# Trunk with feed-forward, convolution and differential attention over 520 token columns

A Trainium2 kernel in raw Bass, and a series of changes to it. Each change is traced through the code, then its result is given.

The kernel runs a list of phases over 512 sequence columns and 8 sample columns. In each phase the sync engine loads weight chunks into `raw`, Scalar rounds them to `w_hi`, Vector forms the remainder `w_lo`, the tensor engine multiplies into PSUM, and Vector drains the sums, in several phases through `scaled`, which multiplies them by `rstd`. Sequence attention has 32 steps: Vector's `maxima` writes the negated row maxima to `nmx`, Scalar's `exps` writes `pr` and the row sums `lsum`, and Vector's `combine` joins the two halves into `at_n` for the transposes. Between these steps the samples' 16 cache pages pass through five `K_SLOTS` and `kprod` into `s_dec`, and one `Exp` into `p_dec` turns the sample scores into weights. Counting semaphores order the engines and the DMAs, and `link` makes Vector wait for its own earlier instruction.

## The inputs

The reference program's inputs, by name, type and shape:

~~~text
x_prompt: float32 [1, 512, 1024]
x_sample: float32 [8, 1, 1024]
state_conv: float32 [1, 8, 30, 1024]
cache_k: float32 [20, 128, 8, 128]
cache_v: float32 [20, 128, 8, 128]
page_table: int32 [8, 2]
norm_ffn: float32 [2, 2, 1024]
ffn_w_in: float32 [2, 2, 1024, 5632]
ffn_w_out: float32 [2, 2, 2816, 1024]
norm_mix: float32 [2, 1024]
conv_w_in: float32 [1, 1024, 2048]
conv_b_in: float32 [1, 2048]
conv_dw: float32 [1, 31, 1024]
conv_dw_b: float32 [1, 1024]
conv_ln_g: float32 [1, 1024]
conv_ln_b: float32 [1, 1024]
conv_w_out: float32 [1, 1024, 1024]
conv_b_out: float32 [1, 1024]
kv_norm: float32 [1024]
w_kv: float32 [1024, 2048]
w_q: float32 [1, 1024, 1024]
lambda_q1: float32 [1, 64]
lambda_k1: float32 [1, 64]
lambda_q2: float32 [1, 64]
lambda_k2: float32 [1, 64]
subln_g: float32 [1, 128]
w_o: float32 [1, 1024, 1024]
norm_final: float32 [1024]
~~~

## The kernel

This version passes the check below. Parts that the changes do not touch are left out, as marked.

~~~python
import math
from contextlib import ExitStack
import numpy as np
import concourse.bass as bass
from concourse import mybir
from concourse.alu_op_type import AluOpType as ALU
F32 = mybir.dt.float32
F32R = mybir.dt.float32r
BF16 = mybir.dt.bfloat16
I32 = mybir.dt.int32
ACT = mybir.ActivationFunctionType
AX = mybir.AxisListType
P = 128
D = 1024
KD = D // P
SEQ = 512
NS = 8
T = SEQ + NS
HALF = T // 2
FF = 2816
KF = FF // P
HEADS = 8
HD = 64
CW = 31
PAST = 256
PAGE = 128
NPG = PAST // PAGE
NPOOL = NS * NPG * 5 // 4
EPS = 1e-6
SCALE = HD ** -0.5
LAM_INIT = 0.8 - 0.6 * math.exp(-0.3 * 1)
KW = KF // 2
MIX = KF - KD
NEG = -1.0e30
VEC = {}
# ... lines 36 to 40 left out
NVEC = _at
C_ID, C_ROT, C_MASK, C_PAIR, C_EVEN, C_ODD = 0, P, 2 * P, 3 * P, 3 * P + HD, 3 * P + HD + 1
NCST = C_ODD + 1
DVE_TAPS, PE_TAPS = 20, 11
LAST_TAPS = (18, 13)
class Phase:
    def __init__(self, kind, tiles, chunks, per, weights, j=0):
        self.kind, self.tiles, self.chunks, self.per, self.weights, self.j = kind, tiles, chunks, per, weights, j
        self.groups = chunks // 4
        self.chunk0 = self.unit0 = self.pair0 = self.h0 = self.set = self.next = None
def plan(w_in, w_out, c_in, c_out, w_kv, w_q, w_o):
    def pair(w, half):
        v = w.rearrange("(k p) (a m c) -> a p m k c", p=P, a=2, c=P)
        return lambda g, c: v[(c % 2) ^ half, :, 2 * g + c // 2, :, :]
    def down(w):
        v = w.rearrange("(f k p) (m c) -> f p m k c", f=2, p=P, c=P)
        return lambda g, c: v[c % 2, :, 2 * g + c // 2, :, :]
    def square(w):
        v = w.rearrange("(k p) (m c) -> p m k c", p=P, c=P)
        return lambda g, c: v[:, 4 * g + c, :, :]
    def ffn(j):
        return [Phase("up", KD, 2 * KF, 1, pair(w_in[j // 2, j % 2], 0), j),
                Phase("down", KW, 2 * KD, 2, down(w_out[j // 2, j % 2]), j)]
# ... lines 64 to 81 left out
def trunk(nc, xT, vec_d, cst_d, rope_d, lam_d, stateT, state, cache_k, cache_v, pages, w_in, w_out, c_in, c_out,
          w_kv, w_q, w_o, y_d, conv_d, new_state_d, k_d, v_d, vs_d):
    q_dram = nc.dram_tensor("q_dram", (NS, D), F32, kind="Internal").ap()
    phases = plan(w_in, w_out, c_in, c_out, w_kv, w_q, w_o)
    KIND = {}
# ... lines 87 to 89 left out
    with ExitStack() as ctx:
        def sb(name, shape, dt=F32):
            return ctx.enter_context(nc.sbuf_tensor(name, shape, dt))
        def sem(name):
            return ctx.enter_context(nc.semaphore(name))
        cursor = [-(-nc.sbuf_base // 32) * 32]
        top = cursor[0]
        def place(name, shape, dt=F32, at=None):
            size = int(np.prod(shape[1:])) * (2 if dt == BF16 else 4)
            if at is None:
                at = cursor[0]
                cursor[0] += -(-size // 32) * 32
            where[name] = (at, at + -(-size // 32) * 32)
            return nc.alloc_sbuf_tensor_at(name, shape, dt, offset=at)
# ... lines 104 to 114 left out
        sq = place("sq", [P, 2, T])
        t_gate = place("t_gate", [P, 2, T])
        t_act = place("t_act", [P, 2, T])
        t_out = place("t_out", [P, 2, T])
        vec = place("vec", [P, NVEC])
        cst = place("cst", [P, NCST])
        ones_d = place("ones_d", [P, P])
        ident_b = place("ident_b", [P, P], BF16)
        mask_b = place("mask_b", [P, P], BF16)
        v_s = place("v_s", [P, HEADS, NS])
        neglam = place("neglam", [P, 1])
        pairco = place("pairco", [P, 1])
        sub_g = place("sub_g", [P, 1])
        lam_s = place("lam_s", [1, 8])
        pages_s = place("pages_s", [1, NS * NPG], I32)
        nmx = place("nmx", [P, 2, 2])
        lsum = place("lsum", [P, 2, 2])
        rl = place("rl", [P, 2, 2])
        mx_s = place("mx_s", [P, 4])
        var = place("var", [P, 6])
        inv = place("inv", [P, 6])
        minus_half = place("minus_half", [P, 6])
        assert cursor[0] <= nc.sbuf_usable_end, cursor[0]
        sb("fence", [P, (cursor[0] - top) // 4])
        XG, HH, HL = where["xg_hi"][0], where["h_hi"][0], where["h_lo"][0]
        room = MIX * T * 4
        def over(base, size, items):
            made, at = [], base
            for name, shape in items:
                made.append(place(name, shape, at=at))
                at = where[name][1]
            assert at <= base + size, (items, at - base - size)
            return made
        lam_row, lam_prod = over(HH, room, [("lam_row", [1, 4, HD]), ("lam_prod", [1, 2, HD])])
# ... lines 149 to 165 left out
        K_SLOTS = [page[:, i, :] for i in range(4)] + [page_4[:, :]]
        V_SLOTS = K_SLOTS + [qb[:, 0, :]]
        ps_all = ctx.enter_context(nc.psum_tensor("ps_all", [P, 8, 512], F32))
# ... lines 169 to 171 left out
        ps_rot = ps_all[:, 6:8, 0:HALF]
        def halves(ap):
            return ap.rearrange("p (a b) -> p a b", a=2)
        raw_full = [sem(f"raw_full{s}") for s in range(4)]
# ... lines 176 to 250 left out
        N_IN = 16 * 3
        N_KV_OUT = 16 * (2 * KD + 1)
        N_OUT = 16 * (KD + 2)
# ... lines 254 to 267 left out
        def wait_then_address(engine, semaphore, value):
            engine.wait_ge(semaphore, value)
            if not isinstance(value, int):
                engine.wait_ge(inputs, N_IN)
        def coming(ph, g, c):
            if c < 2:
                return ph, g, c + 2
            if isinstance(g, int) and g == ph.groups - 1:
                return (ph.next, 0, c - 2) if ph.next else None
            return ph, g + 1, c - 2
        def col(name, i):
            at = VEC[name] + i
            return vec[:, at:at + 1] if isinstance(at, int) else vec[:, bass.ds(at, 1)]
        def at(tensor, m):
            return tensor[:, m, :] if isinstance(m, int) else tensor[:, bass.ds(m, 1), :].rearrange("p a t -> p (a t)")
        def gain(s, k):
            name, i = (("ffn", 0), ("mix", 0), ("ffn", 1), ("kv", 0), ("ffn", 2), ("mix", 1), ("ffn", 3))[s]
            return col(name, KD * i + k)
        SET_AFTER = {("down", 0): 1, ("conv_out", 0): 2, ("down", 1): 3, ("down", 2): 5, ("o", 0): 6, ("down", 3): None}
        SUMS_BEFORE = {("down", 0): KD, ("conv_out", 0): 2 * KD, ("down", 1): 3 * KD, ("down", 2): 4 * KD,
                       ("o", 0): 5 * KD, ("down", 3): 6 * KD}
        MID_DVE = 10
# ... lines 290 to 292 left out
        STEPS = HEADS * (SEQ // P)
        SCORES_AT = NS * NPG + 7
        TURN_AT = SCORES_AT + 4
        BLOCKS = tuple(s * HALF + at for s in range(2) for at in (0, P, HALF - P))
        def shares(m):
            return LAST_TAPS if isinstance(m, int) and m == KD - 1 else (DVE_TAPS, PE_TAPS)
        def diagonal(m, i):
            return diag[:, (m + i // PE_TAPS) % 2 if isinstance(m, int) else m, i % PE_TAPS, :]
        def fresh(ph):
            return ph.kind in ("up", "conv_in", "k", "q") and not (ph.kind == "up" and ph.j == 2)
        @block.sync
        def _(sp):
            def load_chunk(ph, g, c):
                n = ph.chunk0 + 4 * g + c
                if not (isinstance(n, int) and n < 4):
                    wait_then_address(sp, weights_ready, n - 3)
                dst = raw[:, c, 0:ph.tiles * P].rearrange("p (k c) -> p k c", c=P)
                sp.dma_start(dst, ph.weights(g, c)).then_inc(raw_full[c], 16)
            def page_of(i, cache):
                pg = sp.value_load(pages_s[0:1, i:i + 1], min_val=0, max_val=NPOOL - 1)
                return cache[bass.ds(pg, 1), :, :].rearrange("a t f -> (a t) f")
            def load_page(i):
                if i >= len(K_SLOTS):
                    sp.wait_ge(kprod_done, i - len(K_SLOTS) + 1)
                s = i % len(K_SLOTS)
                sp.dma_start(K_SLOTS[s], page_of(i, cache_k)).then_inc(k_page_full[s], 16)
            def load_q(b):
                if b >= 2:
                    sp.wait_ge(kprod_done, NPG * (b - 1))
                sp.dma_start(qb[:, b % 2, :], q_dram[b:b + 1, :].broadcast_to([P, D])).then_inc(qb_full[b % 2], 16)
            def load_v_page(i):
                if i == 0:
                    sp.wait_ge(kprod_done, NS * NPG)
                if i >= len(V_SLOTS):
                    sp.wait_ge(v_page_used, i - len(V_SLOTS) + 1)
                s = i % len(V_SLOTS)
                sp.dma_start(V_SLOTS[s], page_of(i, cache_v)).then_inc(v_page_full[s], 16)
# ... lines 330 to 367 left out
        def _(pe):
            def chunk(ph, g, c, between=(), tiles=None, halves=(0, 1)):
                n = ph.chunk0 + 4 * g + c
                u = ph.unit0 + (4 * g + c if ph.per == 1 else 2 * g + c // 2)
# ... lines 372 to 374 left out
                if part == 0 and not (isinstance(u, int) and u < 2):
                    pe.wait_ge(drained, u - 1)
                opening = isinstance(g, int) and g == 0 and c < ph.per and ph.kind != "v"
                for k in tiles or range(ph.tiles):
# ... lines 379 to 398 left out
            def mean(m, src, out):
                for s in range(2):
                    mm = nc.tensor.matmul(out[:, s, :], ones_d[:, :], src[:, s * HALF:(s + 1) * HALF],
                                          start=m == 0, stop=m == KD - 1)
                return mm
# ... lines 404 to 414 left out
            def conv_mean(m):
                pe.wait_ge(conv_done, m + 1)
                return mean(m, conv[:, m, :], ps_rot)
# ... lines 418 to 441 left out
            def spread(made):
                pe.wait_ge(inv_made, made)
                for i, b in enumerate(BLOCKS):
                    half, at_b = divmod(b, HALF)
                    mm = nc.tensor.matmul(ps_stat[:, half, at_b:at_b + P], inv[:, i:i + 1].broadcast_to([P, P]),
                                          cst[:, C_ID:C_ID + P], start=True, stop=True)
                mm.then_inc(spread_done, 1)
            def rotate(r, u):
                pe.wait_ge(drained, u + 1)
                if r >= 1:
                    pe.wait_ge(sin_done, r)
                for s in range(2):
                    mm = nc.tensor.matmul(ps_rot[:, s, :], cst[:, C_ROT:C_ROT + P],
                                          t_gate[:, r % 2, s * HALF:(s + 1) * HALF], start=True, stop=True)
                mm.then_inc(rot_done, 1)
# ... lines 457 to 479 left out
            def turn_a(s):
                pe.wait_ge(a_done, s + 1)
                if s >= 2:
                    pe.wait_ge(aT_copied, s - 1)
                for k in range(s % (SEQ // P) + 1):
                    mm = nc.tensor.transpose(ps_all[:, 4 + s % 2, k * P:(k + 1) * P],
                                             at_n[:, s % 2, k * P:(k + 1) * P], cst[:, C_ID:C_ID + P])
                mm.then_inc(aT_done, 1)
# ... lines 488 to 497 left out
            def head_stat(h):
                pe.wait_ge(o_squared, h + 1)
                if h:
                    pe.wait_ge(o_normed, h)
                for t in range(SEQ // P):
                    mm = nc.tensor.matmul(ps_all[:, 7, t:t + 1], sq[:, 0, t * P:(t + 1) * P], ones_d[:, 0:1], start=True, stop=True)
                mm.then_inc(o_stat, 1)
            def head_spread(h):
                pe.wait_ge(o_inv, h + 1)
                for t in range(SEQ // P):
                    mm = nc.tensor.matmul(ps_all[:, 7, t * P:(t + 1) * P], inv[:, t:t + 1].broadcast_to([P, P]),
                                          cst[:, C_ID:C_ID + P], start=True, stop=True)
                mm.then_inc(o_spread, 1)
            def turn_q():
                for h in range(HEADS):
                    mm = nc.tensor.transpose(ps_all[0:NS, 4 + h // 4, h % 4 * P:(h % 4 + 1) * P], qT[:, h, SEQ:T],
                                             cst[:, C_ID:C_ID + P])
                mm.then_inc(q_turned, 1)
# ... lines 516 to 540 left out
            def attention():
# ... lines 542 to 585 left out
                nc.tensor.matmul(ps_all[:, 4, 0:HD], inv[0:HD, 0:1].broadcast_to([HD, P]), cst[0:HD, C_ID:C_ID + HD],
                                 start=True, stop=True).then_inc(d_spread, 1)
                chunk(o, 0, 0, tiles=range(KD // 2, KD), halves=(0,))
                chunk(o, 0, 1, halves=(0,))
# ... lines 590 to 643 left out
        def _(act):
            def round_hi(ph, g, c):
                n = ph.chunk0 + 4 * g + c
                act.wait_ge(raw_full[c], 16 * (ph.chunk0 // 4 + g + 1))
                if not (isinstance(n, int) and n < 2):
                    act.wait_ge(chunk_used, n - 1)
                w = ph.tiles * P
                nc.scalar.activation(w_hi[:, c % 2, 0:w], raw[:, c, 0:w], ACT.Copy).then_inc(hi_made, 1)
            def ahead(ph, g, c):
                to = coming(ph, g, c)
                if to:
                    round_hi(*to)
            def x_hi(s, m):
                nc.scalar.activation(xg_hi[:, m, :], x[:, m, :], ACT.Copy, scale=gain(s, m)).then_inc(xg_hi_made, 1)
            act.wait_ge(vec_in, 16)
            round_hi(phases[0], 0, 0)
# ... lines 660 to 672 left out
            act.wait_ge(lam_step, 2)
            nc.scalar.activation(lam_s[0:1, 2:4], lam_s[0:1, 0:2], ACT.Exp).then_inc(lam_step, 1)
            act.dma_start(new_state_d, state[:, 1:CW - 1, :]).then_inc(out_done, 16)
            def up(ph):
                def body(g):
                    for q in range(2):
                        u, p = ph.unit0 + 4 * g + 2 * q, ph.pair0 + 2 * g + q
                        ahead(ph, g, 2 * q)
                        act.wait_ge(drained, u + 1)
                        nc.scalar.activation(t_act[:, q, :], t_gate[:, q, :], ACT.Silu).then_inc(act_done, 1)
                        ahead(ph, g, 2 * q + 1)
                        wait_then_address(act, drained, u + 2)
                        if isinstance(g, int) and g == 0 and q == 0 and ph.j in (1, 2):
                            if ph.j == 1:
# ... lines 687 to 691 left out
            def residual(ph):
                key = (ph.kind, ph.j)
                sums = SUMS_BEFORE[key]
                def body(g):
                    for c in range(4):
                        ahead(ph, g, c)
                        if c % ph.per == ph.per - 1:
                            m = (4 * g + c) if ph.per == 1 else 2 * g + c // 2
                            act.wait_ge(summed, sums + m - 1)
                            wait_then_address(act, drained, ph.unit0 + m + 1)
                            if SET_AFTER[key] is not None:
                                nc.scalar.activation(at(xg_hi, m), at(x, m), ACT.Copy, scale=gain(SET_AFTER[key], m)
# ... lines 704 to 707 left out
            def conv_in(ph):
                def sigmoid(g, q):
                    wait_then_address(act, drained, ph.unit0 + 4 * g + 2 * q + 1)
                    nc.scalar.activation(t_act[:, q, :], t_gate[:, q, :], ACT.Sigmoid, bias=col("b_in", KD + 2 * g + q)
                                         ).then_inc(act_done, 1)
                def diagonals(m, slot, first, count):
                    v, _ = shares(m)
                    for i in range(first, first + count):
                        nc.scalar.activation(diagonal(slot, i), cst[:, C_ID:C_ID + P], ACT.Copy,
                                             scale=col("dw", KD * (v + i) + m)).then_inc(diag_made, 1)
                def body(g):
                    for q in range(2):
# ... lines 720 to 748 left out
                for m in range(KD):
                    act.wait_ge(ln_scaled, m + 1)
                    nc.scalar.activation(t_act[:, m % 2, :], t_gate[:, m % 2, :], ACT.Silu, scale=col("ln_g", m),
                                         bias=col("ln_b", m)).then_inc(ln_done, 1)
                    act.wait_ge(ln_done, m + 1)
                    nc.scalar.activation(h_hi[:, MIX + m, :], t_act[:, m % 2, :], ACT.Copy).then_inc(h_hi_made, 1)
# ... lines 755 to 766 left out
            def store_v(m):
                act.wait_ge(v_turned, m + 1)
                nc.scalar.activation(v_tok[:, m, :], ps_all[:, 6, :], ACT.Copy).then_inc(v_copied, 1)
                act.wait_ge(v_copied, m + 1)
                act.dma_start(v_d[:, m * P:(m + 1) * P].rearrange("(t p) c -> p t c", p=P),
                              v_tok[:, m, :].rearrange("p (t c) -> p t c", c=P)).then_inc(kv_out, 16)
# ... lines 773 to 777 left out
                            store_v(4 * g + c - 1)
                act.wait_ge(chunk_used, ph.chunk0 + ph.chunks)
                for m in range(KD):
                    x_hi(4, m)
                store_v(KD - 1)
                act.wait_ge(vs_copied, KD)
                act.dma_start(vs_d, v_s[:, :, :]).then_inc(kv_out, 16)
            def attention():
                def exps(s):
                    keys = (s % 4 + 1) * P
                    act.wait_ge(max_done, s + 1)
                    if s >= 2:
                        act.wait_ge(a_done, s - 1)
                    for c in range(2):
                        e = nc.scalar.activation(pr[:, s % 2, c, 0:keys], ps_all[:, 2 * (s % 2) + c, 0:keys], ACT.Exp,
                                                 bias=nmx[:, s % 2, c:c + 1],
                                                 accum_out=lsum[:, s % 2, c:c + 1])
                    e.then_inc(exp_done, 1)
                act.wait_ge(q_turned, 1)
                nc.scalar.activation(kprod[0:NS, :].rearrange("p (a c) -> p a c", a=2), ps_all[0:NS, 4:6, :], ACT.Copy
                                     ).then_inc(q_copied, 1)
                act.wait_ge(q_copied, 1)
                act.dma_start(q_dram, kprod[0:NS, :]).then_inc(q_stored, 16)
                exps(0)
                for s in range(STEPS + 5):
                    if s + 1 < STEPS:
                        exps(s + 1)
                    if s < STEPS:
                        keys = (s % 4 + 1) * P
                        act.wait_ge(aT_done, s + 1)
                        nc.scalar.activation(aT[:, s % 2, 0:keys], ps_all[:, 4 + s % 2, 0:keys], ACT.Copy
                                             ).then_inc(aT_copied, 1)
                    if s == SCORES_AT + 1:
                        act.wait_ge(d_max, 1)
                        nc.scalar.activation(p_dec[:, :], ps_all[:, 7, 0:PAST + 1], ACT.Exp, bias=mx_s[:, 1:2],
                                             accum_out=mx_s[:, 2:3]).then_inc(d_exp, 1)
                    h, t = divmod(s - 8, 4)
                    if t == 0 and 0 <= h < HEADS:
                        act.wait_ge(o_normed, h + 1)
                        nc.scalar.activation(h_hi[:, MIX + h, 0:SEQ], sq[:, 1, 0:SEQ], ACT.Copy, scale=sub_g[:, 0:1]
                                             ).then_inc(o_hi_made, 1)
                    h, t = divmod(s - 4, 4)
                    if t == 0 and 0 <= h < HEADS:
                        act.wait_ge(o_done, h + 1)
                        nc.scalar.activation(acc[:, 0:SEQ], ps_all[:, 6, :], ACT.Copy)
                        nc.scalar.activation(sq[:, 0, 0:SEQ], ps_all[:, 6, :], ACT.Square).then_inc(o_squared, 1)
                act.wait_ge(v_page_used, NS * NPG)
                nc.scalar.activation(av[:, SEQ:D], ps_all[0:HD, 3, :], ACT.Copy).then_inc(d_av_copied, 1)
                act.wait_ge(d_out, 2)
                nc.scalar.activation(dec_sq[:, :], dec_o[:, :], ACT.Square).then_inc(d_squared, 1)
                act.wait_ge(d_normed, 1)
                nc.scalar.activation(h_hi[:, MIX:KF, SEQ:T], dec_n[:, :].rearrange("p (h b) -> p h b", h=HEADS),
                                     ACT.Copy, scale=sub_g[:, 0:1]).then_inc(o_hi_made, 1)
            for ph in phases:
                if ph.kind == "up":
# ... lines 833 to 847 left out
        def _(dve):
            links = [0]
            def link(instruction):
                links[0] += 1
                instruction.then_inc(dve_self, 1)
                dve.wait_ge(dve_self, links[0])
            made = [0]
            def split_lo(ph, g, c):
                n = ph.chunk0 + 4 * g + c
                dve.wait_ge(hi_made, n + 1)
                w = ph.tiles * P
                nc.vector.tensor_tensor(w_lo[:, c % 2, 0:w], raw[:, c, 0:w], w_hi[:, c % 2, 0:w], ALU.subtract
                                        ).then_inc(weights_ready, 1)
            def ahead(ph, g, c):
                to = coming(ph, g, c)
                if to:
                    split_lo(*to)
            def x_lo(s, m):
                dve.wait_ge(xg_hi_made, KD * s + m + 1)
                nc.vector.scalar_tensor_tensor(at(xg_lo, m), at(x, m), gain(s, m), at(xg_hi, m), ALU.mult, ALU.subtract
                                               ).then_inc(xg_ready, 1)
            def rms(squares=ps_var):
                made[0] += 1
                dve.wait_ge(var_done, made[0])
                nc.vector.tensor_scalar(var[:, :], squares, EPS, None, ALU.add).then_inc(var_read, 1)
                dve.wait_ge(spread_done, made[0])
                nc.vector.tensor_copy(halves(rstd[:, :]), ps_stat).then_inc(rstd_made, 1)
                dve.wait_ge(rstd_made, made[0])
            def scaled(out, slot):
                return nc.vector.tensor_tensor(halves(out), unit[slot], halves(rstd[:, :]), ALU.mult)
            dve.wait_ge(vec_in, 16)
# ... lines 879 to 890 left out
            dve.wait_ge(lam_step, 1)
            nc.vector.tensor_reduce(lam_s[0:1, 0:2], lam_prod[0:1, :, :], AX.X, ALU.add).then_inc(lam_step, 1)
            dve.wait_ge(lam_step, 3)
            nc.vector.tensor_scalar(lam_s[0:1, 4:5], lam_s[0:1, 3:4], lam_s[0:1, 2:3], LAM_INIT, ALU.subtract, ALU.subtract
                                    ).then_inc(lam_step, 1)
            nc.vector.tensor_scalar(sub_g[:, :], col("sub", 0), 1.0 - LAM_INIT, None, ALU.mult)
            def spread_lambda():
                dve.wait_ge(lam_step, 5)
                link(nc.vector.tensor_scalar(neglam[:, :], ps_all[:, 6, 0:1], float(D), None, ALU.mult))
                nc.vector.scalar_tensor_tensor(pairco[:, :], cst[:, C_ODD:C_ODD + 1], neglam[:, :], cst[:, C_EVEN:C_EVEN + 1],
                                               ALU.mult, ALU.add)
            def up(ph):
                def body(g):
                    for q in range(2):
                        n, p = ph.chunk0 + 4 * g + 2 * q, ph.pair0 + 2 * g + q
                        dve.wait_ge(chunk_used, n + 1)
                        scaled(t_gate[:, q, :], 0).then_inc(drained, 1)
                        ahead(ph, g, 2 * q)
                        dve.wait_ge(chunk_used, n + 2)
                        dve.wait_ge(act_scaled, p + 1 - KD * (ph.j > 0))
                        nc.vector.tensor_tensor(halves(t_out[:, q, :]), unit[1], halves(t_gate[:, q, :]), ALU.mult
                                                ).then_inc(drained, 1)
                        ahead(ph, g, 2 * q + 1)
                groups(dve, ph, body, last=True)
            def residual(ph):
                s = SET_AFTER[ph.kind, ph.j]
                def body(g):
                    for c in range(4):
# ... lines 919 to 922 left out
                        if last:
                            op, by = {"down": (ALU.mult, 0.5), "o": (ALU.mult, 1.0)}.get(ph.kind) or (ALU.add, col("b_out", m))
                            xm = halves(at(x, m))
                            nc.vector.scalar_tensor_tensor(xm, unit[slot], by, xm, op, ALU.add).then_inc(drained, 1)
                        ahead(ph, g, c)
                        if last and s is not None:
# ... lines 929 to 948 left out
            def finish(m, q):
                a = conv[:, m, 0:SEQ] if isinstance(m, int) else conv[:, bass.ds(m, 1), 0:SEQ].rearrange("p a t -> p (a t)")
                dve.wait_ge(pe_tapped, m + 1)
                nc.vector.tensor_tensor(a, a, ps_all[:, 4 + q, :], ALU.add).then_inc(conv_done, 1)
            def conv_in(ph):
                nc.vector.memset(glu[:, :, 0:CW - 1], 0.0).then_inc(glu_pad, 1)
                dve.wait_ge(glu_pad, 1)
                def gate(g, q):
                    dve.wait_ge(chunk_used, ph.chunk0 + 4 * g + 2 * q + 1)
                    scaled(t_gate[:, q, :], 0).then_inc(drained, 1)
                    ahead(ph, g, 2 * q)
                def body(g):
                    for q in range(2):
                        n, m, p = ph.chunk0 + 4 * g + 2 * q, 2 * g + q, ph.pair0 + 2 * g + q
                        following = None if isinstance(m, int) and m == KD - 1 else (g + q, 1 - q)
                        dve.wait_ge(chunk_used, n + 2)
                        scaled(t_out[:, q, :], 1).then_inc(drained, 1)
                        dve.wait_ge(drained, ph.unit0 + 4 * g + 2 * q + 2)
                        dve.wait_ge(act_done, p + 1)
                        nc.vector.scalar_tensor_tensor(glu[:, q, CW - 1:CW - 1 + T], t_out[:, q, :], col("b_in", m), t_act[:, q, :],
# ... lines 969 to 981 left out
                        cs = conv[:, m, SEQ:T] if isinstance(m, int) else conv[:, bass.ds(m, 1), SEQ:T].rearrange("p a t -> p (a t)")
                        nc.vector.tensor_reduce(cs, swin[:, :, :].rearrange("p j b -> p b j"), AX.X, ALU.add).then_inc(win_done, 1)
                        dve.wait_ge(win_done, 2 * m + 2)
                        nc.vector.tensor_scalar(cs, cs, col("dw_b", m), None, ALU.add)
# ... lines 986 to 995 left out
                dve.wait_ge(sq_used, KD)
                nc.vector.tensor_copy(halves(acc[:, :]), ps_stat).then_inc(acc_copied, 1)
                rms(ps_all[:, 6, 0:6])
                def lo(m):
                    dve.wait_ge(h_hi_made, ph.h0 + m + 1)
                    nc.vector.tensor_tensor(h_lo[:, MIX + m, :], t_act[:, m % 2, :], h_hi[:, MIX + m, :], ALU.subtract
                                            ).then_inc(h_ready, 1)
                for m in range(KD):
                    nc.vector.tensor_tensor(t_gate[:, m % 2, :], conv[:, m, :], rstd[:, :], ALU.mult).then_inc(ln_scaled, 1)
                    if m:
                        lo(m - 1)
                lo(KD - 1)
            def rotary(ph):
                r0 = 0 if ph.kind == "k" else KD
                cs = cs_k if ph.kind == "k" else cs_q
                def sine(r):
                    dve.wait_ge(rot_done, r + 1)
                    nc.vector.tensor_tensor(halves(t_out[:, r % 2, :]), ps_rot, halves(cs[:, 1, :]), ALU.mult
                                            ).then_inc(sin_done, 1)
                for g in range(ph.groups):
                    for c in range(4):
                        r = r0 + 4 * g + c
                        dve.wait_ge(chunk_used, ph.chunk0 + 4 * g + c + 1)
                        if r >= 2:
                            dve.wait_ge(rope_done, r - 1)
                        if ph.kind == "q":
                            nc.vector.scalar_tensor_tensor(halves(t_gate[:, r % 2, :]), unit[c % 2], SCALE, halves(rstd[:, :]),
                                                           ALU.mult, ALU.mult).then_inc(drained, 1)
                        else:
                            scaled(t_gate[:, r % 2, :], c % 2).then_inc(drained, 1)
                        ahead(ph, g, c)
                        if r == r0:
                            dve.wait_ge(in_rope[ph.kind == "q"], 16)
                        else:
                            sine(r - 1)
                sine(r0 + KD - 1)
            def v(ph):
                for g in range(ph.groups):
                    for c in range(4):
                        m = 4 * g + c
                        dve.wait_ge(chunk_used, ph.chunk0 + m + 1)
                        if m < 2:
                            dve.wait_ge(rope_done, KD - 1 + m)
                        else:
                            dve.wait_ge(v_turned, m - 1)
                            dve.wait_ge(vs_copied, m - 1)
                        scaled(t_gate[:, m % 2, :], m % 2).then_inc(drained, 1)
                        ahead(ph, g, c)
                for m in range(KD):
                    x_lo(4, m)
                dve.wait_ge(v_turned, KD)
                dve.wait_ge(vs_copied, KD)
            def attention():
                def maxima(s):
                    keys = (s % 4 + 1) * P
                    dve.wait_ge(scores_done, s + 1)
                    nc.vector.tensor_reduce(nmx[:, s % 2, :], ps_all[:, 2 * (s % 2):2 * (s % 2) + 2, 0:keys], AX.X, ALU.max,
                                            negate=True).then_inc(max_done, 1)
                def combine(s):
                    e, keys = s % 2, (s % 4 + 1) * P
                    dve.wait_ge(exp_done, s + 1)
                    link(nc.vector.reciprocal(rl[:, e, :], lsum[:, e, :]))
                    link(nc.vector.tensor_scalar(pr[:, e, 1, 0:keys], pr[:, e, 1, 0:keys], rl[:, e, 1:2], neglam[:, :],
                                                 ALU.mult, ALU.mult))
                    if s >= 2:
                        dve.wait_ge(aT_done, s - 1)
                    nc.vector.scalar_tensor_tensor(at_n[:, e, 0:keys], pr[:, e, 0, 0:keys], rl[:, e, 0:1], pr[:, e, 1, 0:keys],
                                                   ALU.mult, ALU.add).then_inc(a_done, 1)
                def own_scores():
                    nc.vector.memset(z_dec[:, :, :, :], 0.0).then_inc(d_new, 1)
                    dve.wait_ge(d_new, 1)
                    for c in range(2):
                        rows = slice(c * HD, (c + 1) * HD)
                        nc.vector.scalar_tensor_tensor(z_dec[rows, :, :, c].rearrange("p b h -> p h b"), qT[rows, :, SEQ:T], float(D),
                                                       kT[rows, :, SEQ:T], ALU.mult, ALU.mult).then_inc(d_new, 1)
                def sample_maxima():
                    dve.wait_ge(d_scores, 1)
                    nc.vector.tensor_reduce(mx_s[:, 1:2], ps_all[:, 7, 0:PAST + 1], AX.X, ALU.max, negate=True).then_inc(d_max, 1)
                def sample_weights():
                    dve.wait_ge(d_exp, 1)
                    link(nc.vector.reciprocal(mx_s[:, 3:4], mx_s[:, 2:3]))
                    link(nc.vector.tensor_tensor(mx_s[:, 0:1], mx_s[:, 3:4], pairco[:, :], ALU.mult))
                    nc.vector.tensor_scalar(p_dec[:, :], p_dec[:, :], mx_s[:, 0:1], None, ALU.mult).then_inc(d_weights, 1)
                def take_weights():
                    dve.wait_ge(d_turned, 1)
                    dve.wait_ge(d_cleared, 1)
                    link(nc.vector.tensor_copy(an_dec[:, :, :], ps_all[:, 7, 2 * HD:3 * HD].rearrange("p (b h) -> p b h", b=NS)))
                    nc.vector.tensor_copy(at_dec[:, :, :, 0:HEADS], ps_all[:, 7, 0:2 * HD].rearrange("p (g b h) -> p g b h", g=NPG, b=NS)
                                          ).then_inc(d_turned_read, 1)
                    nc.vector.tensor_tensor(own[:, :].rearrange("p (h b) -> p h b", h=HEADS), an_dec[:, :, :].rearrange("p b h -> p h b"),
                                            v_s[:, :, :], ALU.mult).then_inc(d_out, 1)
                maxima(0)
                maxima(1)
                for s in range(STEPS + 6):
# ... lines 1090 to 1099 left out
                        nc.vector.tensor_tensor(sq[:, 1, 0:SEQ], ps_all[:, 7, :], acc[:, 0:SEQ], ALU.mult).then_inc(o_normed, 1)
                    h, t = divmod(s - 9, 4)
                    if t == 0 and 0 <= h < HEADS:
                        dve.wait_ge(o_hi_made, h + 1)
                        nc.vector.scalar_tensor_tensor(h_lo[:, MIX + h, 0:SEQ], sq[:, 1, 0:SEQ], sub_g[:, 0:1], h_hi[:, MIX + h, 0:SEQ],
                                                       ALU.mult, ALU.subtract).then_inc(o_lo_made, 1)
                    if s == 4 + NS * NPG:
                        own_scores()
                    if s == SCORES_AT + 1:
                        sample_maxima()
                    if s == SCORES_AT + 2:
                        sample_weights()
                    if s == TURN_AT + 1:
                        take_weights()
                    if 4 <= s < 4 + NS * NPG:
                        i = s - 4
                        b, g = divmod(i, NPG)
                        dve.wait_ge(k_page_full[i % len(K_SLOTS)], 16 * (i // len(K_SLOTS) + 1))
                        if g == 0:
                            dve.wait_ge(qb_full[b % 2], 16 * (b // 2 + 1))
                        nc.vector.tensor_tensor(kprod[:, :], K_SLOTS[i % len(K_SLOTS)], qb[:, b % 2, :], ALU.mult
                                                ).then_inc(kprod_done, 1)
                        dve.wait_ge(kprod_done, i + 1)
                        nc.vector.tensor_reduce(s_dec[:, g, b, :], kprod[:, :].rearrange("p (j d) -> p j d", d=HD), AX.X,
                                                ALU.add).then_inc(kred_done, 1)
                dve.wait_ge(v_page_used, NS * NPG)
                nc.vector.tensor_copy(av[:, 0:SEQ], ps_all[0:HD, 2, :]).then_inc(d_av_copied, 1)
                dve.wait_ge(d_av_turned, 1)
                dve.wait_ge(d_out, 1)
                nc.vector.tensor_tensor(dec_o[:, :], ps_all[:, 6, 0:HD], own[:, :], ALU.add).then_inc(d_out, 1)
                dve.wait_ge(d_stat, 1)
                nc.vector.tensor_scalar(var[0:HD, 0:1], ps_all[0:HD, 4, 0:1], D / P, EPS, ALU.mult, ALU.add).then_inc(d_inv, 1)
                dve.wait_ge(d_spread, 1)
                nc.vector.tensor_tensor(dec_n[:, :], ps_all[:, 4, 0:HD], dec_o[:, :], ALU.mult).then_inc(d_normed, 1)
                dve.wait_ge(o_hi_made, HEADS + 1)
                nc.vector.scalar_tensor_tensor(h_lo[:, MIX:KF, SEQ:T], dec_n[:, :].rearrange("p (h b) -> p h b", h=HEADS),
                                               sub_g[:, 0:1], h_hi[:, MIX:KF, SEQ:T], ALU.mult, ALU.subtract).then_inc(o_lo_made, 1)
            for ph in phases:
# ... lines 1138 to 1158 left out
        def _(pool):
            nc.gpsimd.memset(ones_d[:, :], 1.0 / D).then_inc(const_done, 1)
            nc.gpsimd.memset(minus_half[:, :], -0.5).then_inc(const_done, 1)
            sums, squares = [KD], [KD]
            def add_tile(m, src):
                if m == 0:
                    i = nc.gpsimd.tensor_copy(acc[:, :], src)
                else:
                    pool.wait_ge(summed, sums[0])
                    i = nc.gpsimd.tensor_tensor(acc[:, :], acc[:, :], src, ALU.add)
                i.then_inc(summed, 1)
                sums[0] += 1
            def add_squares():
                for m in range(KD):
                    squares[0] += 1
                    pool.wait_ge(squared, squares[0])
                    add_tile(m, sq[:, m % 2, :])
            def up(ph):
                def body(g):
                    for q in range(2):
                        p = ph.pair0 + 2 * g + q
                        pool.wait_ge(act_done, p + 1)
                        nc.gpsimd.tensor_tensor(t_gate[:, q, :], t_act[:, q, :], rstd[:, :], ALU.mult).then_inc(act_scaled, 1)
                        pool.wait_ge(h_hi_made, ph.h0 + 2 * g + q + 1)
                        nc.gpsimd.tensor_tensor(at(h_lo, 2 * g + q), t_out[:, q, :], at(h_hi, 2 * g + q), ALU.subtract
                                                ).then_inc(h_ready, 1)
                groups(pool, ph, body)
            def load_for(ph):
                if ph.kind in ("conv_in", "k", "q"):
                    pool.wait_ge(chunk_used, ph.chunk0)
                if ph.kind == "conv_in":
                    pool.dma_start(window[:, :, 0:CW - 1, :], stateT).then_inc(in_state, 16)
                elif ph.kind == "k":
                    pool.dma_start(cs_k[:, :, :], rope_d).then_inc(in_rope[0], 16)
                elif ph.kind == "q":
                    pool.dma_start(cs_q[:, :, :], rope_d).then_inc(in_rope[1], 16)
                    pool.wait_ge(kv_out, N_KV_OUT)
                    pool.dma_start(kT[:, :, :], k_d).then_inc(in_kt, 16)
            def conv_in(ph):
                squares[0] += KD
                rms()
            def rotary(ph):
                r0, u0 = (0, K0) if ph.kind == "k" else (KD, Q0)
                cs, out = (cs_k, k_new) if ph.kind == "k" else (cs_q, qT)
                def both(r):
                    pool.wait_ge(sin_done, r + 1)
                    pool.wait_ge(cos_done, r + 1)
                    nc.gpsimd.tensor_tensor(out[:, r - r0, :], t_act[:, r % 2, :], t_out[:, r % 2, :], ALU.add
                                            ).then_inc(rope_done, 1)
                pool.wait_ge(in_rope[ph.kind == "q"], 16)
                for r in range(r0, r0 + KD):
                    pool.wait_ge(drained, u0 + r - r0 + 1)
                    nc.gpsimd.tensor_tensor(t_act[:, r % 2, :], t_gate[:, r % 2, :], cs[:, 0, :], ALU.mult).then_inc(cos_done, 1)
                    if r > r0:
                        both(r - 1)
                both(r0 + KD - 1)
            def attention():
                pool.wait_ge(chunk_used, KIND["o"][0].chunk0)
                pool.dma_start(vT[:, :, :], v_d.rearrange("(t p) f -> p t f", p=P)).then_inc(in_vt, 16)
                def head_power(h):
                    pool.wait_ge(o_var, h + 1)
                    power(SEQ // P).then_inc(o_inv, 1)
                for h in range(NS * NPG // 4):
                    head_power(h)
                pool.wait_ge(kred_done, NS * NPG)
                nc.gpsimd.memset(at_dec[:, :, :, :], 0.0).then_inc(d_cleared, 1)
                for h in range(NS * NPG // 4, HEADS):
                    head_power(h)
                pool.wait_ge(d_inv, 1)
                power(1, HD).then_inc(d_inv, 1)
            def power(n, rows=P):
                return nc.gpsimd.tensor_tensor(inv[0:rows, 0:n], var[0:rows, 0:n], minus_half[0:rows, 0:n], ALU.pow)
            made = [0]
            def rms():
                made[0] += 1
                pool.wait_ge(var_read, made[0])
                power(len(BLOCKS)).then_inc(inv_made, 1)
            for ph in phases:
                load_for(ph)
# ... lines 1238 to 1247 left out
                elif ph.kind == "v":
                    for m in range(KD):
                        pool.wait_ge(drained, V0 + m + 1)
                        nc.gpsimd.tensor_copy(v_s[:, m, :], t_gate[:, m % 2, SEQ:T]).then_inc(vs_copied, 1)
                else:
                    add_squares()
            rms()
def kernel(**inputs):
# ... lines 1256 to 1258 left out
    def features(t):
        return np.ascontiguousarray(t.reshape(-1, KD, P).transpose(2, 1, 0))
# ... lines 1261 to 1291 left out
    args = [nc.dram_tensor(n, v.shape, mybir.dt.from_np(v.dtype), kind="ExternalInput").ap() for n, v in ins.items()]
    args += [nc.dram_tensor(n, s, F32, kind="ExternalOutput").ap() for n, s in outs.items()]
    trunk(nc, *args)
    r = run_bass_kernel_spmd(nc, [ins], core_ids=[0]).results[0]
    def tokens(t):
        return np.ascontiguousarray(t.transpose(2, 1, 0)).reshape(t.shape[2], -1)
# ... lines 1298 to 1304 left out
~~~

## The check

Each version is built for the chip and then run in the instruction-level simulator with its race detector on. The run must end, and the outputs must be finite and agree with the reference within bounds. A version can fail by a data race (a PSUM bank conflict among them), a semaphore race, a deadlock, NaN or inf, wrong values, a read of memory that it has not written, or a refusal by the build. The simulator fills memory that was never written with NaN and refuses most reads of bytes that still belong to an earlier tile.

## Change 1, to the kernel above

This one passes the check and is taken as given; a later change starts from it.

~~~diff
--- before.py
+++ after.py
@@ -127,9 +127,11 @@
         sub_g = place("sub_g", [P, 1])
         lam_s = place("lam_s", [1, 8])
         pages_s = place("pages_s", [1, NS * NPG], I32)
+        mx = place("mx", [P, 2, 2])
         nmx = place("nmx", [P, 2, 2])
         lsum = place("lsum", [P, 2, 2])
         rl = place("rl", [P, 2, 2])
+        rl2 = place("rl2", [P, 2])
         mx_s = place("mx_s", [P, 4])
         var = place("var", [P, 6])
         inv = place("inv", [P, 6])
@@ -790,7 +792,7 @@
                         act.wait_ge(a_done, s - 1)
                     for c in range(2):
                         e = nc.scalar.activation(pr[:, s % 2, c, 0:keys], ps_all[:, 2 * (s % 2) + c, 0:keys], ACT.Exp,
-                                                 bias=nmx[:, s % 2, c:c + 1],
+                                                 scale=SCALE, bias=nmx[:, s % 2, c:c + 1],
                                                  accum_out=lsum[:, s % 2, c:c + 1])
                     e.then_inc(exp_done, 1)
                 act.wait_ge(q_turned, 1)
@@ -808,8 +810,8 @@
                         nc.scalar.activation(aT[:, s % 2, 0:keys], ps_all[:, 4 + s % 2, 0:keys], ACT.Copy
                                              ).then_inc(aT_copied, 1)
                     if s == SCORES_AT + 1:
-                        act.wait_ge(d_max, 1)
-                        nc.scalar.activation(p_dec[:, :], ps_all[:, 7, 0:PAST + 1], ACT.Exp, bias=mx_s[:, 1:2],
+                        act.wait_ge(d_max, 2)
+                        nc.scalar.activation(p_dec[:, :], ps_all[:, 7, 0:PAST + 1], ACT.Exp, scale=SCALE, bias=mx_s[:, 1:2],
                                              accum_out=mx_s[:, 2:3]).then_inc(d_exp, 1)
                     h, t = divmod(s - 8, 4)
                     if t == 0 and 0 <= h < HEADS:
@@ -1018,11 +1020,7 @@
                         dve.wait_ge(chunk_used, ph.chunk0 + 4 * g + c + 1)
                         if r >= 2:
                             dve.wait_ge(rope_done, r - 1)
-                        if ph.kind == "q":
-                            nc.vector.scalar_tensor_tensor(halves(t_gate[:, r % 2, :]), unit[c % 2], SCALE, halves(rstd[:, :]),
-                                                           ALU.mult, ALU.mult).then_inc(drained, 1)
-                        else:
-                            scaled(t_gate[:, r % 2, :], c % 2).then_inc(drained, 1)
+                        scaled(t_gate[:, r % 2, :], c % 2).then_inc(drained, 1)
                         ahead(ph, g, c)
                         if r == r0:
                             dve.wait_ge(in_rope[ph.kind == "q"], 16)
@@ -1049,8 +1047,8 @@
                 def maxima(s):
                     keys = (s % 4 + 1) * P
                     dve.wait_ge(scores_done, s + 1)
-                    nc.vector.tensor_reduce(nmx[:, s % 2, :], ps_all[:, 2 * (s % 2):2 * (s % 2) + 2, 0:keys], AX.X, ALU.max,
-                                            negate=True).then_inc(max_done, 1)
+                    link(nc.vector.tensor_reduce(mx[:, s % 2, :], ps_all[:, 2 * (s % 2):2 * (s % 2) + 2, 0:keys], AX.X, ALU.max))
+                    nc.vector.tensor_scalar(nmx[:, s % 2, :], mx[:, s % 2, :], -SCALE, None, ALU.mult).then_inc(max_done, 1)
                 def combine(s):
                     e, keys = s % 2, (s % 4 + 1) * P
                     dve.wait_ge(exp_done, s + 1)
@@ -1070,7 +1068,9 @@
                                                        kT[rows, :, SEQ:T], ALU.mult, ALU.mult).then_inc(d_new, 1)
                 def sample_maxima():
                     dve.wait_ge(d_scores, 1)
-                    nc.vector.tensor_reduce(mx_s[:, 1:2], ps_all[:, 7, 0:PAST + 1], AX.X, ALU.max, negate=True).then_inc(d_max, 1)
+                    nc.vector.tensor_reduce(mx_s[:, 0:1], ps_all[:, 7, 0:PAST + 1], AX.X, ALU.max).then_inc(d_max, 1)
+                    dve.wait_ge(d_max, 1)
+                    nc.vector.tensor_scalar(mx_s[:, 1:2], mx_s[:, 0:1], -SCALE, None, ALU.mult).then_inc(d_max, 1)
                 def sample_weights():
                     dve.wait_ge(d_exp, 1)
                     link(nc.vector.reciprocal(mx_s[:, 3:4], mx_s[:, 2:3]))
@@ -1112,14 +1112,8 @@
                     if s == TURN_AT + 1:
                         take_weights()
                     if 4 <= s < 4 + NS * NPG:
-                        i = s - 4
-                        b, g = divmod(i, NPG)
-                        dve.wait_ge(k_page_full[i % len(K_SLOTS)], 16 * (i // len(K_SLOTS) + 1))
-                        if g == 0:
-                            dve.wait_ge(qb_full[b % 2], 16 * (b // 2 + 1))
-                        nc.vector.tensor_tensor(kprod[:, :], K_SLOTS[i % len(K_SLOTS)], qb[:, b % 2, :], ALU.mult
-                                                ).then_inc(kprod_done, 1)
-                        dve.wait_ge(kprod_done, i + 1)
+                        b, g = divmod(s - 4, NPG)
+                        dve.wait_ge(kprod_done, s - 3)
                         nc.vector.tensor_reduce(s_dec[:, g, b, :], kprod[:, :].rearrange("p (j d) -> p j d", d=HD), AX.X,
                                                 ALU.add).then_inc(kred_done, 1)
                 dve.wait_ge(v_page_used, NS * NPG)
@@ -1218,8 +1212,17 @@
                 def head_power(h):
                     pool.wait_ge(o_var, h + 1)
                     power(SEQ // P).then_inc(o_inv, 1)
-                for h in range(NS * NPG // 4):
-                    head_power(h)
+                for i in range(NS * NPG):
+                    b = i // NPG
+                    pool.wait_ge(k_page_full[i % len(K_SLOTS)], 16 * (i // len(K_SLOTS) + 1))
+                    if i % NPG == 0:
+                        pool.wait_ge(qb_full[b % 2], 16 * (b // 2 + 1))
+                    if i:
+                        pool.wait_ge(kred_done, i)
+                    nc.gpsimd.tensor_tensor(kprod[:, :], K_SLOTS[i % len(K_SLOTS)], qb[:, b % 2, :], ALU.mult
+                                            ).then_inc(kprod_done, 1)
+                    if i % 4 == 2:
+                        head_power(i // 4)
                 pool.wait_ge(kred_done, NS * NPG)
                 nc.gpsimd.memset(at_dec[:, :, :, :], 0.0).then_inc(d_cleared, 1)
                 for h in range(NS * NPG // 4, HEADS):
~~~

## Change 2, to the kernel above

~~~diff
--- before.py
+++ after.py
@@ -790,7 +790,7 @@
                         act.wait_ge(a_done, s - 1)
                     for c in range(2):
                         e = nc.scalar.activation(pr[:, s % 2, c, 0:keys], ps_all[:, 2 * (s % 2) + c, 0:keys], ACT.Exp,
-                                                 bias=nmx[:, s % 2, c:c + 1],
+                                                 scale=SCALE, bias=nmx[:, s % 2, c:c + 1],
                                                  accum_out=lsum[:, s % 2, c:c + 1])
                     e.then_inc(exp_done, 1)
                 act.wait_ge(q_turned, 1)
~~~

The change passes `scale=SCALE` to the `Exp` activation in `exps`, with the bias `nmx` left as it is. Two things are to be checked: whether the scores that `exps` reads from `ps_all` carry no `SCALE` from the drain of q in `rotary`, and whether `nmx` as `maxima` writes it is a fit shift for scores multiplied by `SCALE`.

In `rotary` the q phase drains with `scalar_tensor_tensor(halves(t_gate[:, r % 2, :]), unit[c % 2], SCALE, halves(rstd[:, :]),` and two multiplications. `SCALE` is `HD ** -0.5`, which is 0.125 for 64. The cosine and sine products and their sum into `qT` are linear, so `qT` carries the factor, and so does every score that `exps` reads from `ps_all`. With `scale=SCALE` the activation multiplies by 0.125 again: 1/64 of the plain dot product in place of 1/8.

`maxima` writes `nmx` as -M, with M the maximum of the scores as they lie in PSUM. The exponent of a score z is now 0.125·z - M, where it was z - M. The shift M is common to a row and, while the exponentials stay finite and above zero, cancels, because `lsum` sums the same exponentials and `combine` multiplies by its reciprocal. The factor on z does not cancel. Two keys whose scores differ by 4 should weigh 54.6 to 1 and now weigh 1.65 to 1. These flattened weights pass through `at_n` into the sequence rows' output. The samples' weights come from the separate `Exp` into `p_dec`, which is unchanged, so only the sequence output is wrong.

Verdict: it gives wrong values.

Result: the version gave wrong values.

~~~text
output 0 (1, 512, 1024): relative error 9.818e-01 (under 2e-2 is asked for); farthest at (0, 317, 677): -33.72534942626953 for 21.916284561157227
output 1 (8, 1, 1024): relative error 5.874e-06 (under 2e-2 is asked for); farthest at (1, 0, 677): 4.07385778427124 for 4.073600769042969
output 2 (1, 1, 30, 1024): relative error 1.123e-06 (under 2e-2 is asked for); farthest at (0, 0, 21, 96): 3.2006101608276367 for 3.2006261348724365
output 3 (1, 512, 8, 128): relative error 3.803e-06 (under 2e-2 is asked for); farthest at (0, 484, 3, 65): 3.6721572875976562 for 3.6718101501464844
output 4 (1, 512, 8, 128): relative error 1.363e-06 (under 2e-2 is asked for); farthest at (0, 35, 1, 99): -6.718419075012207 for -6.718398094177246
[cut]
~~~

## Change 3, on top of change 1

~~~diff
--- before.py
+++ after.py
@@ -1053,8 +1053,8 @@
                     e, keys = s % 2, (s % 4 + 1) * P
                     dve.wait_ge(exp_done, s + 1)
                     link(nc.vector.reciprocal(rl[:, e, :], lsum[:, e, :]))
-                    link(nc.vector.tensor_scalar(pr[:, e, 1, 0:keys], pr[:, e, 1, 0:keys], rl[:, e, 1:2], neglam[:, :],
-                                                 ALU.mult, ALU.mult))
+                    link(nc.vector.tensor_tensor(rl2[:, e:e + 1], rl[:, e, 1:2], neglam[:, :], ALU.mult))
+                    link(nc.vector.tensor_scalar(pr[:, e, 1, 0:keys], pr[:, e, 1, 0:keys], rl2[:, e:e + 1], None, ALU.mult))
                     if s >= 2:
                         dve.wait_ge(aT_done, s - 1)
                     nc.vector.scalar_tensor_tensor(at_n[:, e, 0:keys], pr[:, e, 0, 0:keys], rl[:, e, 0:1], pr[:, e, 1, 0:keys],
~~~

The change has `combine` multiply `rl[:, e, 1:2]` by `neglam` into `rl2`, and scale the second half of `pr` by that one factor. Two things are to be checked: whether each `link` holds the next instruction until the `rl` or `rl2` value it reads is written, and whether `at_n` receives the same combination of the two halves as with two scalars.

`link` attaches `then_inc(dve_self, 1)` to its instruction, counts it in `links[0]`, and issues `dve.wait_ge(dve_self, links[0])`. `combine` now links three instructions: the `reciprocal` into `rl`, the `tensor_tensor` into `rl2[:, e:e + 1]`, and the `tensor_scalar` on `pr[:, e, 1, 0:keys]`. The Trainium skill's VectorE page warns that a `[P,1]` value used as the next op's scalar is read stale when the two are consecutive and no semaphore stands between. Here each value read has a completed increment before its reader: `rl` before `rl2`, `rl2` before `pr`, and `pr` before the `scalar_tensor_tensor`. `rl2` is `[P, 2]`, so e = 0 and e = 1 have their own columns.

With two scalars the second half became (`pr` · `rl`) · `neglam`; now it is `pr` · (`rl` · `neglam`), the same product with another fp32 rounding. `nmx` is -`SCALE` times the row maximum and `exps` applies `scale=SCALE`, so the largest term is exp(0) = 1, `lsum` is not zero, and `rl` is finite. The last instruction still adds `pr[:, e, 0, 0:keys]` times `rl[:, e, 0:1]`, so `at_n` receives the same combination.

Verdict: it passes the check.

Result: the version passed the check.

## Change 4, on top of change 3

~~~diff
--- before.py
+++ after.py
@@ -1112,8 +1112,14 @@
                     if s == TURN_AT + 1:
                         take_weights()
                     if 4 <= s < 4 + NS * NPG:
-                        b, g = divmod(s - 4, NPG)
-                        dve.wait_ge(kprod_done, s - 3)
+                        i = s - 4
+                        b, g = divmod(i, NPG)
+                        dve.wait_ge(k_page_full[i % len(K_SLOTS)], 16 * (i // len(K_SLOTS) + 1))
+                        if g == 0:
+                            dve.wait_ge(qb_full[b % 2], 16 * (b // 2 + 1))
+                        nc.vector.tensor_tensor(kprod[:, :], K_SLOTS[i % len(K_SLOTS)], qb[:, b % 2, :], ALU.mult
+                                                ).then_inc(kprod_done, 1)
+                        dve.wait_ge(kprod_done, i + 1)
                         nc.vector.tensor_reduce(s_dec[:, g, b, :], kprod[:, :].rearrange("p (j d) -> p j d", d=HD), AX.X,
                                                 ALU.add).then_inc(kred_done, 1)
                 dve.wait_ge(v_page_used, NS * NPG)
@@ -1212,17 +1218,8 @@
                 def head_power(h):
                     pool.wait_ge(o_var, h + 1)
                     power(SEQ // P).then_inc(o_inv, 1)
-                for i in range(NS * NPG):
-                    b = i // NPG
-                    pool.wait_ge(k_page_full[i % len(K_SLOTS)], 16 * (i // len(K_SLOTS) + 1))
-                    if i % NPG == 0:
-                        pool.wait_ge(qb_full[b % 2], 16 * (b // 2 + 1))
-                    if i:
-                        pool.wait_ge(kred_done, i)
-                    nc.gpsimd.tensor_tensor(kprod[:, :], K_SLOTS[i % len(K_SLOTS)], qb[:, b % 2, :], ALU.mult
-                                            ).then_inc(kprod_done, 1)
-                    if i % 4 == 2:
-                        head_power(i // 4)
+                for h in range(NS * NPG // 4):
+                    head_power(h)
                 pool.wait_ge(kred_done, NS * NPG)
                 nc.gpsimd.memset(at_dec[:, :, :, :], 0.0).then_inc(d_cleared, 1)
                 for h in range(NS * NPG // 4, HEADS):
~~~

The change returns the `kprod` products from Pool to the Vector engine, with their page and `qb` waits, and leaves Pool only the `head_power` calls there. Two things are to be checked: whether each product overwrites `kprod` only after the preceding `tensor_reduce` into `s_dec` has read it, and whether `kprod_done` still tells `load_page` and `load_q` correctly when `K_SLOTS` and `qb` are free.

In each of the 16 page steps Vector issues the product into `kprod`, passes `dve.wait_ge(kprod_done, i + 1)`, and then issues the `tensor_reduce` into `s_dec`. The reduce therefore reads a completed product. Product i + 1 stands behind reduce i on the same queue. The Trainium skill states that this queue is strict FIFO (TensorE page) and that a Vector op consumes its last input before its pipe drains (VectorE page). Between reduce i and product i + 1 Vector also passes the `link` waits of `combine`, on instructions issued after the reduce, so the overwrite follows the read, and the kernel above, which passes the check, has these same lines in this order with no `kred_done` wait.

Product j now raises `kprod_done` to j + 1. `load_page(i)` waits for i - 4, so products 0 to i - 5 are complete, and i - 5 was the last reader of slot i % 5. `load_q(b)` waits for 2(b - 1), which includes product 2b - 3, the second page of sample b - 2 and the last reader of that half of `qb`. `load_v_page(0)` waits for 16, all products. Each fill adds 16 to `k_page_full` of its slot, and Vector waits for 16 · (i // 5 + 1). The 16 reduces bring `kred_done` to the 16 that Pool waits for.

Verdict: it passes the check.

Result: the version passed the check.
